# Decoder layer: mLSTM and convolution mixer, then gated feed-forward

A Trainium2 kernel in Tile, and a series of changes to it. Each change is traced through the code, then its result is given.

The kernel keeps most activations transposed, with features on partitions and 512 tokens along the free dimension, in `[P, T]` tiles of tag `t` that share the `slots` pool. Matmul weights other than `w_g` pass by DMA through `raws`, and `w_split` turns them into high and low F32R parts, so that `mm3` forms each product from three matmuls. The mixer builds GLU inputs for a 31-tap convolution, four stabilised mLSTM heads and an output projection; a gated feed-forward block with short convolutions follows. PSUM is divided into five `mm` banks, two `at` banks and one `cv` bank. The framework generates the semaphores from the tiles that each instruction reads and writes, and a slot or bank passes to the next tile of its tag once every access to the earlier tile is done.

## The inputs

The reference program's inputs, by name, type and shape:

~~~text
x: float32 [1, 512, 1024]
c: float32 [1, 1024]
ada_w: float32 [1, 1024, 6144]
ada_b: float32 [1, 6144]
mix_pre_g: float32 [1, 1024]
mix_post_g: float32 [1, 1024]
w_in: float32 [1, 1024, 6152]
qk_conv_w: float32 [1, 4, 2048]
qk_conv_b: float32 [1, 2048]
igate_b: float32 [1, 4]
fgate_b: float32 [1, 4]
ml_norm_g: float32 [1, 1024]
cv_dw_w: float32 [1, 31, 1024]
cv_dw_b: float32 [1, 1024]
cv_ln_g: float32 [1, 1024]
cv_ln_b: float32 [1, 1024]
w_out: float32 [1, 2048, 1024]
ffn_pre_g: float32 [1, 1024]
ffn_post_g: float32 [1, 1024]
ffn_up: float32 [1, 1024, 5632]
ffn_conv_w: float32 [1, 3, 5632]
ffn_conv_b: float32 [1, 5632]
ffn_down: float32 [1, 2816, 1024]
~~~

## The kernel

This version passes the check below.

~~~python
from contextlib import ExitStack
import numpy as np
import concourse.bass as bass
import concourse.tile as tile
from concourse import mybir
from concourse._compat import with_exitstack
from concourse.masks import make_identity
F32 = mybir.dt.float32
F32R = mybir.dt.float32r
BF16 = mybir.dt.bfloat16
AF = mybir.ActivationFunctionType
ALU = mybir.AluOpType
PSUM = bass.MemoryType.PSUM
P = 128
D = 1024
T = 512
KT = D // P
NT = T // P
H = 4
DH = 256
DFF = 2816
NF = DFF // P
CK = 31
EPS = 1e-6
SLOTS = 74
WSLOTS = 20
RAWS = 2
VEC = {}
_n = 0
for _name, _w in [
    ("ada_b", 48), ("mix_pre_g", 8), ("mix_post_g", 8), ("ffn_pre_g", 8), ("ffn_post_g", 8),
    ("ml_norm_g", 8), ("cv_dw_b", 8), ("cv_ln_g", 8), ("cv_ln_b", 8), ("qk_conv_b", 16),
    ("ffn_conv_b", 44), ("qk_conv_w", 64), ("cv_dw_w", 248), ("ffn_conv_w", 132), ("gate_b", 32),
]:
    VEC[_name] = (_n, _n + _w)
    _n += _w
NVEC = _n
@with_exitstack
def decoder_layer(ctx, tc, xT, c, adaT, vecs, w_glu, w_qko, w_v, w_g, w_out, w_up, w_down, out):
    nc = tc.nc
    V, S, G, PE = nc.vector, nc.scalar, nc.gpsimd, nc.tensor
    const = ctx.enter_context(tc.tile_pool(name="const", bufs=1))
    slots = ctx.enter_context(tc.tile_pool(name="slots", bufs=SLOTS))
    wpool = ctx.enter_context(tc.tile_pool(name="wpool", bufs=WSLOTS))
    raws = ctx.enter_context(tc.tile_pool(name="raws", bufs=RAWS))
    small = ctx.enter_context(tc.tile_pool(name="small", bufs=6))
    psum = ctx.enter_context(tc.tile_pool(name="psum", bufs=1, space=PSUM))
    def slot(name, dt=F32):
        return slots.tile([P, T], dt, tag="t", name=name)
    def mmbank(name):
        return psum.tile([P, T], F32, tag="mm", bufs=5, name=name)
    def atbank(name):
        return psum.tile([P, T], F32, tag="at", bufs=2, name=name)
    ident = const.tile([P, P], F32, name="ident")
    make_identity(nc, ident)
    ones = const.tile([P, P], F32, name="ones")
    V.memset(ones, 1.0)
    tri = const.tile([P, P], F32, name="tri")
    G.affine_select(out=tri, in_=ones, pattern=[[1, P]], compare_op=ALU.is_ge, fill=0.0, base=0, channel_multiplier=-1)
    cmask = const.tile([P, P], F32, name="cmask")
    V.memset(cmask, 0.0)
    G.affine_select(out=cmask, in_=cmask, pattern=[[1, P]], compare_op=ALU.is_ge, fill=1e30, base=0, channel_multiplier=-1)
    zero = const.tile([P, 1], F32, name="zero")
    V.memset(zero, 0.0)
    mhalf = const.tile([P, NT], F32, name="mhalf")
    V.memset(mhalf, -0.5)
    ones_r = const.tile([P, 2], F32R, name="ones_r")
    V.tensor_copy(ones_r, ones[:, :2])
    vec = const.tile([P, NVEC], F32, name="vec")
    cb = const.tile([P, D], F32, name="cb")
    nc.sync.dma_start(cb, c.partition_broadcast(P))
    xt = [slot(f"x{j}") for j in range(KT)]
    for j in range(KT):
        nc.sync.dma_start(xt[j], xT[:, j, :])
    nc.sync.dma_start(vec, vecs)
    def vcol(name, i):
        a = VEC[name][0] + i
        return vec[:, a : a + 1]
    def vcols(name, i, n):
        a = VEC[name][0] + i
        return vec[:, a : a + n]
    S.activation(cb, cb, AF.Silu)
    mod = const.tile([P, 48], F32, name="mod")
    def ada_pair(idx, engines):
        r = raws.tile([P, 2048], F32, tag="raw", name=f"ada{idx}")
        nc.sync.dma_start(r, adaT[idx])
        for i in range(2):
            src = r[:, i * D : (i + 1) * D]
            dst = mod[:, 2 * idx + i : 2 * idx + i + 1]
            if engines[i] == "v":
                junk = small.tile([P, D], BF16, tag="junk", bufs=1, name=f"junk{idx}_{i}")
                V.scalar_tensor_tensor(out=junk, in0=src, scalar=1.0, in1=cb, op0=ALU.mult, op1=ALU.mult, accum_out=dst)
            else:
                G.tensor_tensor(out=src, in0=src, in1=cb, op=ALU.mult)
                S.activation(src, src, AF.Copy, accum_out=dst)
        V.tensor_tensor(out=mod[:, 2 * idx : 2 * idx + 2], in0=mod[:, 2 * idx : 2 * idx + 2],
                        in1=vcols("ada_b", 2 * idx, 2), op=ALU.add)
    gs1 = const.tile([P, KT], F32, name="gs1")
    gs2 = const.tile([P, KT], F32, name="gs2")
    gp1 = const.tile([P, KT], F32, name="gp1")
    gp2 = const.tile([P, KT], F32, name="gp2")
    def w_split(src, name, pool=None, tag="w"):
        n = src.shape[1]
        pool = pool or wpool
        hi = pool.tile([P, T], F32R, tag=tag, name=f"{name}h")
        lo = pool.tile([P, T], F32R, tag=tag, name=f"{name}l")
        S.activation(hi[:, :n], src, AF.Copy)
        G.tensor_tensor(out=lo[:, :n], in0=src, in1=hi[:, :n].bitcast(F32), op=ALU.subtract)
        return hi, lo
    def w_load(view, name, pool=None, tag="w"):
        n = view.shape[1]
        r = raws.tile([P, 2048], F32, tag="raw", name=name)
        nc.sync.dma_start(r[:, :n], view)
        return [w_split(r[:, a : min(a + T, n)], f"{name}_{a}", pool, tag) for a in range(0, n, T)]
    def blk(pieces, b):
        hi, lo = pieces[b // 4]
        a = (b % 4) * P
        return hi[:, a : a + P], lo[:, a : a + P]
    def mm3(ps, a, b, start, stop):
        PE.matmul(ps, a[0], b[0], start=start, stop=False)
        PE.matmul(ps, a[0], b[1], start=False, stop=False)
        PE.matmul(ps, a[1], b[0], start=False, stop=stop)
    def colsum(acc, n, name):
        ps = atbank(name)
        for i in range(n // P):
            PE.matmul(ps[:, i : i + 1], acc[:, i * P : (i + 1) * P], ones[:, :1], start=True, stop=True)
        return ps
    def bcast(col, n, name):
        ps = atbank(name)
        for i in range(n // P):
            PE.matmul(ps[:, i * P : (i + 1) * P], col[:, i : i + 1].to_broadcast([P, P]), ident, start=True, stop=True)
        return ps
    def rms_factor(acc, n, scale, name):
        m = n // P
        ps = colsum(acc, n, f"{name}_s")
        t = small.tile([P, NT], F32, tag="rt", name=f"{name}_t")
        V.tensor_scalar(out=t[:, :m], in0=ps[:, :m], scalar1=scale, scalar2=EPS, op0=ALU.mult, op1=ALU.add)
        r = small.tile([P, NT], F32, tag="rr", name=f"{name}_r")
        G.tensor_tensor(out=r[:, :m], in0=t[:, :m], in1=mhalf[:, :m], op=ALU.pow)
        return bcast(r, n, f"{name}_b")
    acc = slot("xacc")
    for j in range(KT):
        sq = slot(f"xsq{j}")
        S.activation(sq, xt[j], AF.Square)
        if j == 0:
            first = sq
        else:
            V.tensor_tensor(out=acc, in0=first if j == 1 else acc, in1=sq, op=ALU.add)
    rb = rms_factor(acc, T, 1.0 / D, "rx")
    u = [None] * KT
    def make_u(j, src, n, gs, sh, rb, hi, lo, name):
        t = slots.tile([P, T], F32, tag="t", name=f"{name}t")[:, :n]
        V.scalar_tensor_tensor(out=t, in0=src, scalar=gs, in1=rb, op0=ALU.mult, op1=ALU.mult)
        S.activation(hi, t, AF.Identity, bias=sh)
        V.scalar_tensor_tensor(out=lo, in0=t, scalar=sh, in1=hi.bitcast(F32), op0=ALU.add, op1=ALU.subtract)
    glu_ps = {}
    G0 = 4
    glu_w = {}
    def glu_weights(i):
        glu_w[i] = w_load(w_glu[i], f"wglu{i}")
    for j in range(KT):
        ada_pair(j, "vg" if j % 2 else "vg")
        t1 = small.tile([P, 1], F32, tag="t1", name=f"t1_{j}")
        V.tensor_scalar(out=t1, in0=mod[:, 2 * j : 2 * j + 1], scalar1=1.0, scalar2=vcol("mix_pre_g", j), op0=ALU.add, op1=ALU.mult)
        hi, lo = slot(f"uh{j}", F32R), slot(f"ul{j}", F32R)
        make_u(j, xt[j], T, t1, mod[:, 2 * j + 1 : 2 * j + 2], rb[:, :T], hi, lo, f"u{j}")
        u[j] = (hi, lo)
        if j < G0 // 2:
            glu_weights(j)
    tiles0 = []
    for i in range(G0):
        tiles0.append((mmbank(f"glu{i}"), i // 2, i % 2))
    for k in range(KT):
        for ps, pr, half in tiles0:
            mm3(ps, blk(glu_w[pr], half * KT + k), u[k], k == 0, k == KT - 1)
    for ps, pr, half in tiles0:
        glu_ps[pr, half] = ps
    cvx = [None] * KT
    def glu_gate(i):
        t = slot(f"gt{i}")
        S.activation(t, glu_ps[i, 1], AF.Tanh, scale=0.5)
        V.scalar_tensor_tensor(out=t, in0=t, scalar=1.0, in1=glu_ps[i, 0], op0=ALU.add, op1=ALU.mult)
        cvx[i] = t
    def proj(ps, pieces, off):
        for k in range(KT):
            mm3(ps, blk(pieces, off + k), u[k], k == 0, k == KT - 1)
    for i in range(G0 // 2):
        glu_gate(i)
    for i in range(G0 // 2, KT):
        glu_weights(i)
        for half in range(2):
            ps = mmbank(f"glu{i}_{half}")
            proj(ps, glu_w[i], half * KT)
            glu_ps[i, half] = ps
        glu_gate(i)
    cvw = const.tile([P, CK * KT], F32, name="cvw")
    V.tensor_scalar(out=cvw, in0=vcols("cv_dw_w", 0, CK * KT), scalar1=0.5, scalar2=None, op0=ALU.mult)
    wg = const.tile([P, KT * 2 * H], F32, name="wg")
    nc.sync.dma_start(wg, w_g)
    wgh, wgl = w_split(wg, "wg")
    gps = atbank("gates")
    gv = gps[:, : NT * 2 * H].rearrange("p (t g) -> p t g", t=NT)
    for tt in range(NT):
        for k in range(KT):
            ts = slice(tt * P, (tt + 1) * P)
            gs = slice(k * 2 * H, (k + 1) * 2 * H)
            mm3(gv[:, tt, :], (u[k][0][:, ts], u[k][1][:, ts]), (wgh[:, gs], wgl[:, gs]), k == 0, k == KT - 1)
    gz = const.tile([P, NT, 2 * H], F32, name="gz")
    V.tensor_tensor(out=gz, in0=gv, in1=vcols("gate_b", 0, NT * 2 * H).rearrange("p (t g) -> p t g", t=NT), op=ALU.add)
    def g16(name):
        return const.tile([P, NT, H], F32, name=name)
    fpre = gz[:, :, H : 2 * H]
    fa, fe, fu, fl, fr, lf = (g16(f"g_{i}") for i in ("fa", "fe", "fu", "fl", "fr", "lf"))
    S.activation(fa, fpre, AF.Abs)
    S.activation(fe, fa, AF.Exp, scale=-1.0)
    V.tensor_scalar(out=fu, in0=fe, scalar1=1.0, scalar2=None, op0=ALU.add)
    S.activation(fl, fu, AF.Ln)
    V.reciprocal(fr, fu)
    V.scalar_tensor_tensor(out=fa, in0=fu, scalar=-1.0, in1=fe, op0=ALU.add, op1=ALU.subtract)
    V.tensor_tensor(out=fr, in0=fr, in1=fa, op=ALU.mult)
    V.tensor_tensor(out=fl, in0=fl, in1=fr, op=ALU.subtract)
    V.scalar_tensor_tensor(out=lf, in0=fpre, scalar=0.0, in1=fl, op0=ALU.min, op1=ALU.subtract)
    fps = atbank("fcum")
    fv = fps[:, : NT * H].rearrange("p (t h) -> p t h", t=NT)
    for tt in range(NT):
        for cc in range(tt + 1):
            PE.matmul(fv[:, tt, :], tri if cc == tt else ones, lf[:, cc, :], start=cc == 0, stop=cc == tt)
    Fc, ga = g16("Fc"), g16("ga")
    V.tensor_copy(Fc, fv)
    V.tensor_tensor(out=ga, in0=gz[:, :, :H], in1=Fc, op=ALU.subtract)
    aps = atbank("aT")
    for tt in range(NT):
        PE.matmul(aps[:H, tt * P : (tt + 1) * P], ga[:, tt, :], ident, start=True, stop=True)
    Mr = const.tile([H, T], F32, name="Mr")
    V.tensor_tensor_scan(out=Mr, data0=aps[:H, :], data1=zero[:H, :].to_broadcast([H, T]), initial=0.0, op0=ALU.max, op1=ALU.max)
    mps = atbank("mtok")
    mv = mps[:, : NT * H].rearrange("p (t h) -> p t h", t=NT)
    for tt in range(NT):
        PE.matmul(mv[:, tt, :], Mr[:, tt * P : (tt + 1) * P], ident[:H, :H], start=True, stop=True)
    em = g16("em")
    V.tensor_tensor(out=em, in0=Fc, in1=mv, op=ALU.add)
    S.activation(em, em, AF.Exp, scale=-1.0)
    OFF = [0, 512, 896, 1152]
    NS = [T - cc * P for cc in range(NT)]
    PLACE = [(0, 0), (1, 0), (2, 0), (1, 384)]
    def head_tiles(name, dt):
        three = [slots.tile([P, T], dt, tag="t", name=f"{name}{i}") for i in range(3)]
        return [three[s][:, a : a + n] for (s, a), n in zip(PLACE, NS)]
    E = [None] * H
    def make_E(h):
        mb = atbank(f"Mb{h}")
        PE.matmul(mb, ident[:H, h : h + 1].to_broadcast([H, P]), Mr, start=True, stop=True)
        md = slot(f"Md{h}")
        V.tensor_tensor(out=md.rearrange("p (t m) -> p t m", t=NT), in0=mb.rearrange("p (t m) -> p t m", t=NT),
                        in1=cmask[:, None, :].to_broadcast([P, NT, P]), op=ALU.add)
        E[h] = head_tiles(f"E{h}", F32)
        for cc in range(NT):
            b = ga[:, cc, h : h + 1]
            S.activation(E[h][cc][:, :P], md[:, cc * P : (cc + 1) * P], AF.Exp, bias=b, scale=-1.0)
            if cc < NT - 1:
                S.activation(E[h][cc][:, P:], mb[:, (cc + 1) * P :], AF.Exp, bias=b, scale=-1.0)
    for h in range(H):
        make_E(h)
    vh = [[None] * 2 for _ in range(H)]
    for hf in range(2):
        wv = []
        for q in range(2):
            wv += w_load(w_v[2 * hf + q], f"wv{hf}_{q}")
        for h in (2 * hf, 2 * hf + 1):
            for pr in range(2):
                vh[h][pr] = (slot(f"vh{h}_{pr}", F32R), slot(f"vl{h}_{pr}", F32R))
        for tt in range(NT):
            ps = mmbank(f"v{hf}_{tt}")
            ts = slice(tt * P, (tt + 1) * P)
            for k in range(KT):
                mm3(ps, (u[k][0][:, ts], u[k][1][:, ts]), wv[k], k == 0, k == KT - 1)
            for hh in range(2):
                hi, lo = (x[:, (tt % 2) * DH : (tt % 2 + 1) * DH] for x in vh[2 * hf + hh][tt // 2])
                src = ps[:, hh * DH : (hh + 1) * DH]
                S.activation(hi, src, AF.Copy)
                V.tensor_tensor(out=lo, in0=src, in1=hi.bitcast(F32), op=ALU.subtract)
    def conv4(ps, i, name):
        t = slot(f"{name}c")
        w = lambda tap: vcol("qk_conv_w", tap * 16 + i)
        S.activation(t, ps, AF.Identity, bias=vcol("qk_conv_b", i), scale=w(3))
        for d in range(1, 4):
            V.scalar_tensor_tensor(out=t[:, d:], in0=ps[:, : T - d], scalar=w(3 - d), in1=t[:, d:], op0=ALU.mult, op1=ALU.add)
        S.activation(t, t, AF.Silu)
        hi, lo = slot(f"{name}h", F32R), slot(f"{name}l", F32R)
        S.activation(hi, t, AF.Copy)
        V.tensor_tensor(out=lo, in0=t, in1=hi.bitcast(F32), op=ALU.subtract)
        return hi, lo
    ghalf = const.tile([P, KT], F32, name="ghalf")
    V.tensor_scalar(out=ghalf, in0=vcols("ml_norm_g", 0, KT), scalar1=0.5, scalar2=None, op0=ALU.mult)
    hy = [None] * (2 * KT)
    for h in range(H):
        qs, ks, so = [], [], []
        pieces = []
        for part in range(3):
            pieces += w_load(w_qko[3 * h + part], f"wqko{h}_{part}")
        for i in range(6):
            ps = mmbank(f"qko{h}_{i}")
            proj(ps, pieces, i * KT)
            e = 2 * h + i % 2
            if i < 2:
                qs.append(conv4(ps, e, f"q{h}_{i}"))
            elif i < 4:
                ks.append(conv4(ps, 8 + e, f"k{h}_{i}"))
            else:
                t = slot(f"so{h}_{i}")
                S.activation(t, ps, AF.Tanh, scale=0.5)
                V.tensor_scalar(out=t, in0=t, scalar1=1.0, scalar2=ghalf[:, e : e + 1], op0=ALU.add, op1=ALU.mult)
                so.append(t)
        ph, pl = head_tiles(f"ph{h}", F32R), head_tiles(f"pl{h}", F32R)
        for cc in range(NT):
            n = NS[cc]
            sp = atbank(f"s{h}_{cc}")
            for d in range(2):
                kk = tuple(x[:, cc * P : (cc + 1) * P] for x in ks[d])
                qq = tuple(x[:, cc * P :] for x in qs[d])
                mm3(sp[:, :n], kk, qq, d == 0, d == 1)
            pf = slots.tile([P, T], F32, tag="t", name=f"p{h}_{cc}")[:, :n]
            V.scalar_tensor_tensor(out=pf, in0=sp[:, :n], scalar=DH**-0.5, in1=E[h][cc], op0=ALU.mult, op1=ALU.mult)
            S.activation(ph[cc], pf, AF.Copy)
            V.tensor_tensor(out=pl[cc], in0=pf, in1=ph[cc].bitcast(F32), op=ALU.subtract)
        ssq = small.tile([P, NT], F32, tag="ssq", name=f"ssq{h}")
        dm = small.tile([P, NT], F32, tag="dm", name=f"dm{h}")
        hn = [slot(f"hn{h}_{i}") for i in range(2)]
        for tt in range(NT):
            o = atbank(f"o{h}_{tt}")
            for cc in range(tt + 1):
                a = (tt - cc) * P
                lh, ll = ph[cc][:, a : a + P], pl[cc][:, a : a + P]
                vhi, vlo = (x[:, (cc % 2) * DH : (cc % 2 + 1) * DH] for x in vh[h][cc // 2])
                num, den = o[:, :DH], o[:, DH : DH + 2]
                last = cc == tt
                PE.matmul(num, lh, vhi, start=cc == 0, stop=False, skip_group_check=True)
                PE.matmul(num, lh, vlo, start=False, stop=False, skip_group_check=True)
                PE.matmul(den, lh, ones_r, start=False, stop=False, skip_group_check=True)
                PE.matmul(num, ll, vhi, start=False, stop=last, skip_group_check=True)
                PE.matmul(den, ll, ones_r, start=False, stop=last, skip_group_check=True)
            junk = small.tile([P, DH], F32, tag="junk2", bufs=2, name=f"junko{h}_{tt}")
            hv = hn[tt // 2][:, (tt % 2) * DH : (tt % 2 + 1) * DH]
            S.activation(junk, o[:, :DH], AF.Square, accum_out=ssq[:, tt : tt + 1])
            S.activation(dm[:, tt : tt + 1], o[:, DH : DH + 1], AF.Abs)
            V.tensor_copy(hv, o[:, :DH])
        rd = small.tile([P, NT], F32, tag="rd", name=f"rd{h}")
        fac = small.tile([P, NT], F32, tag="fac", name=f"fac{h}")
        V.tensor_tensor(out=dm, in0=dm, in1=em[:, :, h], op=ALU.max)
        V.reciprocal(rd, dm)
        V.tensor_tensor(out=ssq, in0=ssq, in1=rd, op=ALU.mult)
        V.tensor_tensor(out=ssq, in0=ssq, in1=rd, op=ALU.mult)
        V.tensor_scalar(out=ssq, in0=ssq, scalar1=1.0 / DH, scalar2=EPS, op0=ALU.mult, op1=ALU.add)
        G.tensor_tensor(out=fac, in0=ssq, in1=mhalf, op=ALU.pow)
        V.tensor_tensor(out=fac, in0=fac, in1=rd, op=ALU.mult)
        for tt in range(NT):
            hv = hn[tt // 2][:, (tt % 2) * DH : (tt % 2 + 1) * DH]
            V.tensor_scalar(out=hv, in0=hv, scalar1=fac[:, tt : tt + 1], scalar2=None, op0=ALU.mult)
        for e in range(2):
            tp = atbank(f"hT{h}_{e}")
            for tt in range(NT):
                src = hn[tt // 2][:, (tt % 2) * DH + e * P : (tt % 2) * DH + (e + 1) * P]
                PE.transpose(tp[:, tt * P : (tt + 1) * P], src, ident)
            t = so[e]
            V.tensor_tensor(out=t, in0=tp, in1=t, op=ALU.mult)
            hi, lo = slot(f"hh{h}_{e}", F32R), slot(f"hl{h}_{e}", F32R)
            S.activation(hi, t, AF.Copy)
            V.tensor_tensor(out=lo, in0=t, in1=hi.bitcast(F32), op=ALU.subtract)
            hy[2 * h + e] = (hi, lo)
    ys = [None] * KT
    ysum = slot("ysum")
    for j in range(KT):
        cp = psum.tile([P, T], F32, tag="cv", bufs=1, name=f"cv{j}")
        w = lambda tap: cvw[:, tap * KT + j : tap * KT + j + 1]
        S.activation(cp, cvx[j], AF.Identity, bias=vcol("cv_dw_b", j), scale=w(CK - 1))
        for d in range(1, CK):
            V.scalar_tensor_tensor(out=cp[:, d:], in0=cvx[j][:, : T - d], scalar=w(CK - 1 - d), in1=cp[:, d:], op0=ALU.mult, op1=ALU.add)
        y = slot(f"y{j}")
        S.activation(y, cp, AF.Copy)
        if j:
            G.tensor_tensor(out=ysum, in0=ys[0] if j == 1 else ysum, in1=y, op=ALU.add)
        ys[j] = y
    for idx in range(8, 20):
        ada_pair(idx, "gg")
    cs = colsum(ysum, T, "ymean")
    nm = small.tile([P, NT], F32, tag="rt", name="nm")
    V.tensor_scalar(out=nm, in0=cs[:, :NT], scalar1=-1.0 / D, scalar2=None, op0=ALU.mult)
    mb = bcast(nm, T, "ymb")
    dsum = slot("dsum")
    prev = None
    for j in range(KT):
        V.tensor_tensor(out=ys[j], in0=ys[j], in1=mb, op=ALU.add)
        sq = slot(f"ysq{j}")
        S.activation(sq, ys[j], AF.Square)
        if j:
            G.tensor_tensor(out=dsum, in0=prev if j == 1 else dsum, in1=sq, op=ALU.add)
        prev = sq
    yb = rms_factor(dsum, T, 1.0 / D, "ry")
    for j in range(KT):
        V.tensor_tensor(out=ys[j], in0=ys[j], in1=yb, op=ALU.mult)
        S.activation(ys[j], ys[j], AF.Silu, bias=vcol("cv_ln_b", j), scale=vcol("cv_ln_g", j))
        hi, lo = slot(f"yh{j}", F32R), slot(f"yl{j}", F32R)
        S.activation(hi, ys[j], AF.Copy)
        V.tensor_tensor(out=lo, in0=ys[j], in1=hi.bitcast(F32), op=ALU.subtract)
        hy[KT + j] = (hi, lo)
    V.tensor_tensor(out=gp1, in0=mod[:, 16:24], in1=vcols("mix_post_g", 0, KT), op=ALU.mult)
    for j in range(KT):
        V.tensor_scalar(out=gs2[:, j : j + 1], in0=mod[:, 24 + 2 * j : 25 + 2 * j], scalar1=1.0,
                        scalar2=vcol("ffn_pre_g", j), op0=ALU.add, op1=ALU.mult)
    x1 = [slot(f"x1_{j}") for j in range(KT)]
    for j in range(KT):
        nc.sync.dma_start(x1[j], xT[:, j, :])
    HALVES = [slice(0, 256), slice(256, 512)]
    FULL = 5
    mg = [slot(f"mg{j}") for j in range(KT)]
    macc = slot("macc")
    x1acc = slot("x1acc")
    order = list(range(2 * KT))
    def mix_evac(ps, n, j, ts, gp, dst, acc, name):
        S.activation(dst[j][:, ts], ps[:, :n], AF.Identity, scale=gp[:, j : j + 1])
        sq = slots.tile([P, T], F32, tag="t", name=f"{name}sq")[:, :n]
        S.activation(sq, ps[:, :n], AF.Square)
        return sq
    def add_to(acc, ts, sq, first):
        if first:
            V.tensor_copy(acc[:, ts], sq)
        else:
            V.tensor_tensor(out=acc[:, ts], in0=acc[:, ts], in1=sq, op=ALU.add)
    wo = {}
    for j in range(FULL):
        wo[j] = w_load(w_out[j], f"wo{j}")
        ps = mmbank(f"mix{j}")
        for n_, k in enumerate(order):
            mm3(ps, blk(wo[j], k), hy[k], n_ == 0, n_ == 2 * KT - 1)
        sq = mix_evac(ps, T, j, slice(0, T), gp1, mg, macc, f"mix{j}")
        add_to(macc, slice(0, T), sq, j == 0)
    for j in range(FULL, KT):
        wo[j] = w_load(w_out[j], f"wo{j}", slots, "t")
    for hf, ts in enumerate(HALVES):
        for j in range(FULL, KT):
            ps = mmbank(f"mix{j}_{hf}")
            for n_, k in enumerate(order):
                mm3(ps[:, :256], blk(wo[j], k), tuple(z[:, ts] for z in hy[k]), n_ == 0, n_ == 2 * KT - 1)
            sq = mix_evac(ps, 256, j, ts, gp1, mg, macc, f"mix{j}_{hf}")
            add_to(macc, ts, sq, False)
    u2 = [(slot(f"u2h{j}", F32R), slot(f"u2l{j}", F32R)) for j in range(KT)]
    for hf, ts in enumerate(HALVES):
        rb = rms_factor(macc[:, ts], 256, 1.0 / D, f"rm{hf}")
        for j in range(KT):
            V.tensor_tensor(out=mg[j][:, ts], in0=mg[j][:, ts], in1=rb[:, :256], op=ALU.mult)
            (V if j % 2 else G).tensor_tensor(out=x1[j][:, ts], in0=x1[j][:, ts], in1=mg[j][:, ts], op=ALU.add)
            sq = slots.tile([P, T], F32, tag="t", name=f"x1sq{j}_{hf}")[:, :256]
            S.activation(sq, x1[j][:, ts], AF.Square)
            add_to(x1acc, ts, sq, j == 0)
        rb = rms_factor(x1acc[:, ts], 256, 1.0 / D, f"rf{hf}")
        for j in range(KT):
            make_u(j, x1[j][:, ts], 256, gs2[:, j : j + 1], mod[:, 25 + 2 * j : 26 + 2 * j], rb[:, :256],
                   u2[j][0][:, ts], u2[j][1][:, ts], f"u2_{j}_{hf}")
    up_w = {}
    early = []
    for i in range(2):
        up_w[i] = w_load(w_up[i], f"wup{i}", slots, "t")
        for half in range(2):
            early.append((mmbank(f"up{i}_{half}"), i, half))
    for ts in HALVES:
        for k in range(KT):
            for ps, i, half in early:
                mm3(ps[:, ts], blk(up_w[i], half * KT + k), tuple(z[:, ts] for z in u2[k]), k == 0, k == KT - 1)
    def conv3(ps, i, name):
        t = slot(f"{name}c")
        w = lambda tap: vcol("ffn_conv_w", tap * 44 + i)
        S.activation(t, ps, AF.Identity, bias=vcol("ffn_conv_b", i), scale=w(2))
        for d in range(1, 3):
            V.scalar_tensor_tensor(out=t[:, d:], in0=ps[:, : T - d], scalar=w(2 - d), in1=t[:, d:], op0=ALU.mult, op1=ALU.add)
        return t
    f = []
    for i in range(NF):
        if i < 2:
            pa, pg = early[2 * i][0], early[2 * i + 1][0]
        else:
            pieces = w_load(w_up[i], f"wup{i}")
            both = []
            for half in range(2):
                ps = mmbank(f"up{i}_{half}")
                for k in range(KT):
                    mm3(ps, blk(pieces, half * KT + k), u2[k], k == 0, k == KT - 1)
                both.append(ps)
            pa, pg = both
        a = conv3(pa, i, f"fa{i}")
        g = conv3(pg, NF + i, f"fg{i}")
        S.activation(g, g, AF.Silu)
        V.tensor_tensor(out=a, in0=a, in1=g, op=ALU.mult)
        hi, lo = slot(f"fh{i}", F32R), slot(f"fl{i}", F32R)
        S.activation(hi, a, AF.Copy)
        V.tensor_tensor(out=lo, in0=a, in1=hi.bitcast(F32), op=ALU.subtract)
        f.append((hi, lo))
    for idx in range(20, 24):
        ada_pair(idx, "gg")
    V.tensor_tensor(out=gp2, in0=mod[:, 40:48], in1=vcols("ffn_post_g", 0, KT), op=ALU.mult)
    fg = [slot(f"fo{j}") for j in range(KT)]
    facc = slot("facc")
    pieces = []
    DFULL = 6
    def down_blk(j, k):
        b = j * NF + k
        while len(pieces) * 4 <= b:
            n = len(pieces) // 4
            r = raws.tile([P, 2048], F32, tag="raw", name=f"wd{n}")
            nc.sync.dma_start(r, w_down[n])
            for a in range(4):
                q = 4 * n + a
                where = (slots, "t") if q == DFULL * NF // 4 else (wpool, "w")
                pieces.append(w_split(r[:, a * T : (a + 1) * T], f"wd{q}", *where))
        return blk(pieces, b)
    for j in range(DFULL):
        ps = mmbank(f"dn{j}")
        for k in range(NF):
            mm3(ps, down_blk(j, k), f[k], k == 0, k == NF - 1)
        sq = mix_evac(ps, T, j, slice(0, T), gp2, fg, facc, f"dn{j}")
        add_to(facc, slice(0, T), sq, j == 0)
    for hf, ts in enumerate(HALVES):
        for j in range(DFULL, KT):
            ps = mmbank(f"dn{j}_{hf}")
            for k in range(NF):
                mm3(ps[:, :256], down_blk(j, k), tuple(z[:, ts] for z in f[k]), k == 0, k == NF - 1)
            sq = mix_evac(ps, 256, j, ts, gp2, fg, facc, f"dn{j}_{hf}")
            add_to(facc, ts, sq, False)
        rb = rms_factor(facc[:, ts], 256, 1.0 / D, f"ro{hf}")
        for j in range(KT):
            V.tensor_tensor(out=fg[j][:, ts], in0=fg[j][:, ts], in1=rb[:, :256], op=ALU.mult)
            (V if j % 2 else G).tensor_tensor(out=fg[j][:, ts], in0=fg[j][:, ts], in1=x1[j][:, ts], op=ALU.add)
            nc.sync.dma_start(out[:, j, ts], fg[j][:, ts])
def _layout(i):
    f = lambda n: np.asarray(i[n])
    c_ = np.ascontiguousarray
    w_in = f("w_in")[0]
    def cols(w, n0):
        return w[:, n0 : n0 + P].reshape(-1, P, P).transpose(1, 0, 2)
    def tiles(w, starts, per):
        blocks = [cols(w, s).reshape(P, -1) for s in starts]
        return c_(np.stack([np.concatenate(blocks[a : a + per], 1) for a in range(0, len(blocks), per)]))
    vec = lambda v: v.reshape(-1, P).T
    taps = lambda w: np.concatenate([vec(r) for r in w], 1)
    gate_b = np.concatenate([f("igate_b")[0], f("fgate_b")[0]])
    ada_order = [b * KT + j for j in range(KT) for b in (1, 0)] + [2 * KT + j for j in range(KT)]
    ada_order += [b * KT + j for j in range(KT) for b in (4, 3)] + [5 * KT + j for j in range(KT)]
    adaT = f("ada_w")[0].T.reshape(48, P, D)[ada_order]
    vecs = {
        "ada_b": vec(f("ada_b")[0])[:, ada_order],
        "gate_b": np.broadcast_to(np.tile(gate_b, NT), (P, NT * 2 * H)),
        "qk_conv_w": taps(f("qk_conv_w")[0]), "cv_dw_w": taps(f("cv_dw_w")[0]), "ffn_conv_w": taps(f("ffn_conv_w")[0]),
    }
    parts = [vecs[n] if n in vecs else vec(f(n)[0]) for n in VEC]
    qko = [(base + h * DH + e * P) for h in range(H) for base in (0, D, 3 * D) for e in range(2)]
    a0 = 4 * D + 2 * H
    wd = f("ffn_down")[0]
    down = np.concatenate([cols(wd, j * P).reshape(P, -1) for j in range(KT)], 1)
    return {
        "xT": c_(f("x")[0].T.reshape(KT, P, T).transpose(1, 0, 2)),
        "c": c_(f("c")[0]),
        "adaT": c_(adaT.reshape(24, 2, P, D).transpose(0, 2, 1, 3).reshape(24, P, 2 * D)),
        "vecs": c_(np.concatenate(parts, 1)),
        "w_glu": tiles(w_in, [a0 + b * D + j * P for j in range(KT) for b in range(2)], 2),
        "w_qko": tiles(w_in, qko, 2),
        "w_v": c_(w_in[:, 2 * D : 3 * D].reshape(2, 4, P, 2, T).transpose(3, 0, 2, 1, 4).reshape(4, P, 4 * T)),
        "w_g": c_(w_in[:, 4 * D : a0].reshape(KT, P, 2 * H).transpose(1, 0, 2).reshape(P, -1)),
        "w_out": tiles(f("w_out")[0], [j * P for j in range(KT)], 1),
        "w_up": tiles(f("ffn_up")[0], [b * DFF + j * P for j in range(NF) for b in range(2)], 2),
        "w_down": c_(down.reshape(P, 11, 2048).transpose(1, 0, 2)),
    }
def kernel(**inputs):
    import concourse.bacc as bacc
    from concourse.bass_utils import run_bass_kernel_spmd
    nc = bacc.Bacc("TRN2", target_bir_lowering=False, num_devices=1, dynamic_dma_scratch_size=1024)
    arrays, args = {}, []
    for name, a in _layout(inputs).items():
        arrays[f"in_{name}"] = a
        args.append(nc.dram_tensor(f"in_{name}", a.shape, mybir.dt.from_np(a.dtype), kind="ExternalInput").ap())
    out = nc.dram_tensor("out", (P, KT, T), F32, kind="ExternalOutput").ap()
    with tile.TileContext(nc) as tc:
        decoder_layer(tc, *args, out)
    r = run_bass_kernel_spmd(nc, [arrays], core_ids=[0])
    got = r.results[0]["out"]
    return np.ascontiguousarray(got.transpose(2, 1, 0).reshape(1, T, D))
~~~

## The check

Each version is built for the chip and then run in the instruction-level simulator with its race detector on. The run must end, and the outputs must be finite and agree with the reference within bounds. A version can fail by a data race (a PSUM bank conflict among them), a semaphore race, a deadlock, NaN or inf, wrong values, a read of memory that it has not written, or a refusal by the build. The simulator fills memory that was never written with NaN and refuses most reads of bytes that still belong to an earlier tile. Tile gives a tile its slot at its first write; tiles of one tag take their slots in the order in which the code first writes them, while other ready work may be reordered; a deadlock over slots is found when the kernel is built.

## Change 1, to the kernel above

~~~diff
--- before.py
+++ after.py
@@ -22,8 +22,8 @@
 NF = DFF // P
 CK = 31
 EPS = 1e-6
-SLOTS = 74
-WSLOTS = 20
+SLOTS = 75
+WSLOTS = 22
 RAWS = 2
 VEC = {}
 _n = 0
@@ -58,10 +58,12 @@
     tri = const.tile([P, P], F32, name="tri")
     G.affine_select(out=tri, in_=ones, pattern=[[1, P]], compare_op=ALU.is_ge, fill=0.0, base=0, channel_multiplier=-1)
     cmask = const.tile([P, P], F32, name="cmask")
-    V.memset(cmask, 0.0)
-    G.affine_select(out=cmask, in_=cmask, pattern=[[1, P]], compare_op=ALU.is_ge, fill=1e30, base=0, channel_multiplier=-1)
-    zero = const.tile([P, 1], F32, name="zero")
+    zero = const.tile([P, T], F32, name="zero")
     V.memset(zero, 0.0)
+    G.affine_select(out=cmask, in_=zero[:, :P], pattern=[[1, P]], compare_op=ALU.is_ge, fill=1e30, base=0, channel_multiplier=-1)
+    sel = const.tile([H, H, P], F32, name="sel")
+    G.affine_select(out=sel, in_=zero[:H, : H * P].rearrange("k (h m) -> k h m", h=H), pattern=[[1, H], [0, P]],
+                    compare_op=ALU.not_equal, fill=1.0, base=0, channel_multiplier=-1)
     mhalf = const.tile([P, NT], F32, name="mhalf")
     V.memset(mhalf, -0.5)
     ones_r = const.tile([P, 2], F32R, name="ones_r")
@@ -88,7 +90,7 @@
             src = r[:, i * D : (i + 1) * D]
             dst = mod[:, 2 * idx + i : 2 * idx + i + 1]
             if engines[i] == "v":
-                junk = small.tile([P, D], BF16, tag="junk", bufs=1, name=f"junk{idx}_{i}")
+                junk = small.tile([P, D], BF16, tag="junk", bufs=2, name=f"junk{idx}_{i}")
                 V.scalar_tensor_tensor(out=junk, in0=src, scalar=1.0, in1=cb, op0=ALU.mult, op1=ALU.mult, accum_out=dst)
             else:
                 G.tensor_tensor(out=src, in0=src, in1=cb, op=ALU.mult)
@@ -211,7 +213,7 @@
         return const.tile([P, NT, H], F32, name=name)
     fpre = gz[:, :, H : 2 * H]
     fa, fe, fu, fl, fr, lf = (g16(f"g_{i}") for i in ("fa", "fe", "fu", "fl", "fr", "lf"))
-    S.activation(fa, fpre, AF.Abs)
+    V.tensor_scalar(out=fa, in0=fpre, scalar1=0.0, scalar2=None, op0=ALU.abs_max)
     S.activation(fe, fa, AF.Exp, scale=-1.0)
     V.tensor_scalar(out=fu, in0=fe, scalar1=1.0, scalar2=None, op0=ALU.add)
     S.activation(fl, fu, AF.Ln)
@@ -232,7 +234,7 @@
     for tt in range(NT):
         PE.matmul(aps[:H, tt * P : (tt + 1) * P], ga[:, tt, :], ident, start=True, stop=True)
     Mr = const.tile([H, T], F32, name="Mr")
-    V.tensor_tensor_scan(out=Mr, data0=aps[:H, :], data1=zero[:H, :].to_broadcast([H, T]), initial=0.0, op0=ALU.max, op1=ALU.max)
+    V.tensor_tensor_scan(out=Mr, data0=aps[:H, :], data1=zero[:H, :], initial=0.0, op0=ALU.max, op1=ALU.max)
     mps = atbank("mtok")
     mv = mps[:, : NT * H].rearrange("p (t h) -> p t h", t=NT)
     for tt in range(NT):
@@ -249,7 +251,7 @@
     E = [None] * H
     def make_E(h):
         mb = atbank(f"Mb{h}")
-        PE.matmul(mb, ident[:H, h : h + 1].to_broadcast([H, P]), Mr, start=True, stop=True)
+        PE.matmul(mb, sel[:, h, :], Mr, start=True, stop=True)
         md = slot(f"Md{h}")
         V.tensor_tensor(out=md.rearrange("p (t m) -> p t m", t=NT), in0=mb.rearrange("p (t m) -> p t m", t=NT),
                         in1=cmask[:, None, :].to_broadcast([P, NT, P]), op=ALU.add)
@@ -342,11 +344,10 @@
             junk = small.tile([P, DH], F32, tag="junk2", bufs=2, name=f"junko{h}_{tt}")
             hv = hn[tt // 2][:, (tt % 2) * DH : (tt % 2 + 1) * DH]
             S.activation(junk, o[:, :DH], AF.Square, accum_out=ssq[:, tt : tt + 1])
-            S.activation(dm[:, tt : tt + 1], o[:, DH : DH + 1], AF.Abs)
+            V.tensor_scalar(out=dm[:, tt : tt + 1], in0=o[:, DH : DH + 1], scalar1=em[:, tt, h : h + 1], scalar2=None, op0=ALU.abs_max)
             V.tensor_copy(hv, o[:, :DH])
         rd = small.tile([P, NT], F32, tag="rd", name=f"rd{h}")
         fac = small.tile([P, NT], F32, tag="fac", name=f"fac{h}")
-        V.tensor_tensor(out=dm, in0=dm, in1=em[:, :, h], op=ALU.max)
         V.reciprocal(rd, dm)
         V.tensor_tensor(out=ssq, in0=ssq, in1=rd, op=ALU.mult)
         V.tensor_tensor(out=ssq, in0=ssq, in1=rd, op=ALU.mult)
@@ -500,26 +501,23 @@
     fg = [slot(f"fo{j}") for j in range(KT)]
     facc = slot("facc")
     pieces = []
-    DFULL = 6
     def down_blk(j, k):
         b = j * NF + k
         while len(pieces) * 4 <= b:
             n = len(pieces) // 4
-            r = raws.tile([P, 2048], F32, tag="raw", name=f"wd{n}")
-            nc.sync.dma_start(r, w_down[n])
-            for a in range(4):
-                q = 4 * n + a
-                where = (slots, "t") if q == DFULL * NF // 4 else (wpool, "w")
-                pieces.append(w_split(r[:, a * T : (a + 1) * T], f"wd{q}", *where))
+            if 16 * (n + 1) > FULL * NF:
+                pieces.extend(w_load(w_down[n], f"wd{n}", slots, "t"))
+            else:
+                pieces.extend(w_load(w_down[n], f"wd{n}"))
         return blk(pieces, b)
-    for j in range(DFULL):
+    for j in range(FULL):
         ps = mmbank(f"dn{j}")
         for k in range(NF):
             mm3(ps, down_blk(j, k), f[k], k == 0, k == NF - 1)
         sq = mix_evac(ps, T, j, slice(0, T), gp2, fg, facc, f"dn{j}")
         add_to(facc, slice(0, T), sq, j == 0)
     for hf, ts in enumerate(HALVES):
-        for j in range(DFULL, KT):
+        for j in range(FULL, KT):
             ps = mmbank(f"dn{j}_{hf}")
             for k in range(NF):
                 mm3(ps[:, :256], down_blk(j, k), tuple(z[:, ts] for z in f[k]), k == 0, k == NF - 1)
~~~

The change enlarges `slots` and `wpool`, widens `zero`, adds `sel` for the `Mb` broadcast, doubles `junk`, moves absolute values to `abs_max`, and splits the down projection at `FULL`, with later weights in `slots`. Two things are to be checked: whether all pools together fit in an SBUF partition, and whether `slots` can hold the down weights kept across `HALVES` beside `f`, `fg`, `facc` and `x1`.

A `[P, T]` buffer takes 2 KiB per partition, so `slots` takes 150 KiB and `wpool` 44. With tiles padded to 32 bytes, `const` was 13184 bytes; `zero` adds 2016 and `sel` 2048, reserved on all partitions although `sel` uses four. That makes 16.84 KiB, and the three pools reach 210.84. The Trainium skill's SBUF page gives 224 KiB per partition, so under 13.16 remain for `raws`, whose two `[P, 2048]` buffers need 16. The build refuses `raws`.

The second place fails too. `f` holds 44 slots, `x1` 8, `facc` 1 and `fg` 5 after the `FULL` loop: 58 of 75. Weight pieces 27 to 43, two tiles each, are read in both halves. The 17 free slots end at the high tile of piece 35. `dn7_0` starts with piece 38, and `dn5_1` takes its bank after `dn7_0`, so nothing is released: a deadlock. Slots are assigned only when `tile.TileContext` exits, after the pools in `decoder_layer` are laid out, so `raws` is met first.

Verdict: the build refuses it.

Result: the version was refused by the build.

~~~text
ValueError: Not enough space for pool "raws" with 16 kb per partition, max_allocated=0 in MemoryType.SB. There was 12 kb per partition left
  Pool allocated at kernel.py:45
  line 579, in kernel: decoder_layer(tc, *args, out)
~~~

## Change 2, to the kernel above

~~~diff
--- before.py
+++ after.py
@@ -22,7 +22,8 @@
 NF = DFF // P
 CK = 31
 EPS = 1e-6
-SLOTS = 74
+SLOTS = 67
+ADAS = 6
 WSLOTS = 20
 RAWS = 2
 VEC = {}
@@ -43,6 +44,7 @@
     slots = ctx.enter_context(tc.tile_pool(name="slots", bufs=SLOTS))
     wpool = ctx.enter_context(tc.tile_pool(name="wpool", bufs=WSLOTS))
     raws = ctx.enter_context(tc.tile_pool(name="raws", bufs=RAWS))
+    adas = ctx.enter_context(tc.tile_pool(name="adas", bufs=ADAS))
     small = ctx.enter_context(tc.tile_pool(name="small", bufs=6))
     psum = ctx.enter_context(tc.tile_pool(name="psum", bufs=1, space=PSUM))
     def slot(name, dt=F32):
@@ -51,6 +53,8 @@
         return psum.tile([P, T], F32, tag="mm", bufs=5, name=name)
     def atbank(name):
         return psum.tile([P, T], F32, tag="at", bufs=2, name=name)
+    def cvbank(name):
+        return psum.tile([P, T], F32, tag="cv", bufs=1, name=name)
     ident = const.tile([P, P], F32, name="ident")
     make_identity(nc, ident)
     ones = const.tile([P, P], F32, name="ones")
~~~

The change lowers `SLOTS` from 74 to 67, opens a pool `adas` with `ADAS` buffers, and defines a helper `cvbank`, neither of which any later line uses. Two things are to be checked: whether 67 slots cover the most tiles of tag `t` live at once, such as `hy`, `x1`, `mg`, `macc` and the `wo` pieces, and whether the unused `adas` and `cvbank` leave allocation unaffected.

In head 0, `u` holds 16 slots, `cvx` 8, `E` 12, `vh` 16, `qs` and `ks` 8 and `so` 2, 62 in all; with two `E` tiles released, `pl[2]` brings the count to 67. In the feed-forward loop at `i` = 20, `u2` 16, `x1` 8, `f` 40, `a`, `hi` and `lo` make 67.

Before the `wo` pieces, `hy` holds 32, `x1` 8, `mg` 5 and `macc` 1, leaving 21 slots for 24 tiles. Those admit `wo[5]`, `wo[6]` and five tiles of `wo[7]`. `mix7_0` can then start on its first piece, and `mix5_1` takes the fourth of five `mm` banks. Its matmuls read only `hy` and `wo[5]`, so they are ready and run early, releasing eight slots. The last three `wo[7]` tiles enter; with three more `mg` tiles and a square the count is 46 + 16 + 3 + 1 = 66.

`adas` receives no `tile()` call, so it has no tag and no bytes. `cvbank` is never called, so `cv` stays one bank of eight. `slots` itself shrinks by 14 KiB.

Verdict: it passes the check.

Result: the version passed the check.

## Change 3, to the kernel above

~~~diff
--- before.py
+++ after.py
@@ -58,10 +58,12 @@
     tri = const.tile([P, P], F32, name="tri")
     G.affine_select(out=tri, in_=ones, pattern=[[1, P]], compare_op=ALU.is_ge, fill=0.0, base=0, channel_multiplier=-1)
     cmask = const.tile([P, P], F32, name="cmask")
-    V.memset(cmask, 0.0)
-    G.affine_select(out=cmask, in_=cmask, pattern=[[1, P]], compare_op=ALU.is_ge, fill=1e30, base=0, channel_multiplier=-1)
-    zero = const.tile([P, 1], F32, name="zero")
+    zero = const.tile([P, T], F32, name="zero")
     V.memset(zero, 0.0)
+    G.affine_select(out=cmask, in_=zero[:, :P], pattern=[[1, P]], compare_op=ALU.is_ge, fill=1e30, base=0, channel_multiplier=-1)
+    sel = const.tile([H, H, P], F32, name="sel")
+    G.affine_select(out=sel, in_=zero[:H, : H * P].rearrange("k (h m) -> k h m", h=H), pattern=[[1, H], [0, P]],
+                    compare_op=ALU.not_equal, fill=1.0, base=0, channel_multiplier=-1)
     mhalf = const.tile([P, NT], F32, name="mhalf")
     V.memset(mhalf, -0.5)
     ones_r = const.tile([P, 2], F32R, name="ones_r")
@@ -88,7 +90,7 @@
             src = r[:, i * D : (i + 1) * D]
             dst = mod[:, 2 * idx + i : 2 * idx + i + 1]
             if engines[i] == "v":
-                junk = small.tile([P, D], BF16, tag="junk", bufs=1, name=f"junk{idx}_{i}")
+                junk = small.tile([P, D], BF16, tag="junk", bufs=2, name=f"junk{idx}_{i}")
                 V.scalar_tensor_tensor(out=junk, in0=src, scalar=1.0, in1=cb, op0=ALU.mult, op1=ALU.mult, accum_out=dst)
             else:
                 G.tensor_tensor(out=src, in0=src, in1=cb, op=ALU.mult)
~~~

The change widens `zero` to `[P, T]`, builds `cmask` from it, adds a constant `sel` that nothing reads yet, and gives `junk` two buffers. Two things are to be checked: whether the wider `zero`, the new `sel` and the second `junk` buffer fit in the SBUF partition with the other pools, and whether `zero[:H, :].to_broadcast([H, T])` in the scan still yields `[H, T]` zeros.

`zero` becomes `[P, T]` F32, 2048 bytes where the padded `[P, 1]` tile took 32. `sel` is `[H, H, P]`, 4 × 128 × 4 = 2048 bytes, reserved on every partition although only four are written. The other `const` tiles sum to 13152 bytes, so `const` reaches 17248 bytes, or 16.84 KiB. `slots` takes 74 × 2 = 148 KiB, `wpool` 40 and `raws` 16.

Those four pools, opened before `small`, use 220.84 KiB. The Trainium skill's SBUF page gives 224 KiB per partition on this chip, less DMA scratch, so under 3.16 KiB remain. `small` now needs two `junk` buffers of 2048 bytes, two `junk2` buffers of 1024 and 7 × 6 × 32 bytes for the small tags: 7488 bytes, or 7.3125 KiB. It does not fit.

The scan is unharmed: `zero[:H, :]` is already `[H, T]`, `V.memset(zero, 0.0)` fills all of it, and the broadcast names the same shape. The build stops at the space for `small`.

Verdict: the build refuses it.

Result: the version was refused by the build.

~~~text
ValueError: Not enough space for pool "small" with 7.3125 kb per partition, max_allocated=0 in MemoryType.SB. There was 2 kb per partition left
  Pool allocated at kernel.py:46
  line 583, in kernel: decoder_layer(tc, *args, out)
~~~

## Change 4, to the kernel above

~~~diff
--- before.py
+++ after.py
@@ -130,23 +130,25 @@
         for i in range(n // P):
             PE.matmul(ps[:, i * P : (i + 1) * P], col[:, i : i + 1].to_broadcast([P, P]), ident, start=True, stop=True)
         return ps
-    def rms_factor(acc, n, scale, name):
+    def rms_bcast(ps, n, scale, name):
         m = n // P
-        ps = colsum(acc, n, f"{name}_s")
         t = small.tile([P, NT], F32, tag="rt", name=f"{name}_t")
         V.tensor_scalar(out=t[:, :m], in0=ps[:, :m], scalar1=scale, scalar2=EPS, op0=ALU.mult, op1=ALU.add)
         r = small.tile([P, NT], F32, tag="rr", name=f"{name}_r")
         G.tensor_tensor(out=r[:, :m], in0=t[:, :m], in1=mhalf[:, :m], op=ALU.pow)
         return bcast(r, n, f"{name}_b")
-    acc = slot("xacc")
+    def rms_factor(acc, n, scale, name):
+        return rms_bcast(colsum(acc, n, f"{name}_s"), n, scale, name)
+    xs = atbank("rx_s")
     for j in range(KT):
         sq = slot(f"xsq{j}")
         S.activation(sq, xt[j], AF.Square)
-        if j == 0:
-            first = sq
-        else:
-            V.tensor_tensor(out=acc, in0=first if j == 1 else acc, in1=sq, op=ALU.add)
-    rb = rms_factor(acc, T, 1.0 / D, "rx")
+        for tt in range(NT):
+            PE.matmul(xs[:, tt : tt + 1], sq[:, tt * P : (tt + 1) * P], ones[:, :1], start=j == 0 and tt == 0, stop=j == KT - 1,
+                      skip_group_check=True)
+    rps = rms_bcast(xs, T, 1.0 / D, "rx")
+    rb = slot("rb")
+    S.activation(rb, rps, AF.Copy)
     u = [None] * KT
     def make_u(j, src, n, gs, sh, rb, hi, lo, name):
         t = slots.tile([P, T], F32, tag="t", name=f"{name}t")[:, :n]
~~~

The change replaces the running sum `acc` with matmuls that accumulate column sums of each `sq` in `xs`, splits `rms_bcast` from `rms_factor`, and copies the broadcast factor into slot `rb`. Two things are to be checked: whether the four columns of `xs` accumulate correctly with a single `start` in their bank, and whether `rb` can hold its slot through the `make_u` loop without blocking later tiles.

Each matmul into `xs` takes `sq[:, tt * P : (tt + 1) * P]` as stationary operand, so it writes one column on all 128 partitions. `start` is true only for `j` = 0, `tt` = 0. The Trainium skill's PSUM page says that such a matmul clears the written-bits of its whole bank over the quadrants it writes, here all four. Columns 1 to 3 then find their bits clear at `j` = 0 and overwrite; for `j` from 1 to 7 all four columns find them set and add. No later `start` touches the bank while `xs` holds it, and same-bank accesses stay in code order. `rms_bcast` reads the finished sums, each over 8 × 128 squares.

`xs` and `rps` use the two `at` banks; `rps` is free again after `S.activation(rb, rps, AF.Copy)`. Each `sq` leaves its slot after its four matmuls. Through the `make_u` loop, `xt` needs at most 8 slots, `u` 16, `rb` one and each `t` one, far below 74. `make_u(7)` is the last reader of `rb`, and nothing before it waits on that slot.

Verdict: it passes the check.

Result: the version passed the check.
